# A change to a kernel

A Trainium2 kernel in raw Bass. Each change is traced through the code before it is run; then its result is given, and at the end why.

## The inputs

From the reference program:

~~~python
D_MODEL = 1024
BATCH = 1
SEQ = 256
DEPTH = 1
GRID_W = 64
CTX_LEN = 256
HEAD_DIM = 64
A_HEADS = 4
R_HEADS = 4
R_DK = 64
R_DV = 128
A_QK = A_HEADS * 2 * HEAD_DIM
A_V = A_HEADS * 2 * HEAD_DIM
R_QK = R_HEADS * R_DK
R_V = R_HEADS * R_DV
D_IN = 2 * A_QK + A_V + 2 * R_QK + 2 * R_V
D_MIX = A_V + R_V
Q_BLOCK = 128
RET_CHUNK = 128
ROPE_BASE = 10000.0
N_EXPERTS = 64
N_GROUPS = 8
TOPK_GROUPS = 4
TOP_K = 8
D_EXPERT = D_MODEL // 4
D_SHARED = D_MODEL // 4
ROUTED_SCALE = 2.5
MOE_BLOCK = 128
NORM_EPS = 1e-6
DEPTH_2 = 2
CHUNK = 64
N_EVEN = (DEPTH_2 + 1) // 2
N_ODD = DEPTH_2 // 2
DEEPNORM_ALPHA = (2.0 * DEPTH_2) ** 0.25
DEEPNORM_BETA = (8.0 * DEPTH_2) ** -0.25
D_FF = 2816
N_SUB = 3
LN_EPS = 1e-5
RMS_EPS = 1e-6
NEG_INF = -1e30
A_HEADS_2 = 8
A_HEAD_DIM = 64
A_WIDTH = A_HEADS_2 * A_HEAD_DIM
IDX_HEADS = 8
IDX_DIM = 64
TOPK_MAX = 256
SPARSE_Q_BLOCK = 32
B_HEADS = 4
B_HEAD_DIM = 128
B_WIDTH = B_HEADS * B_HEAD_DIM
CONV_K = 4
EVEN_IN = sum(EVEN_SIZES)
C_HEADS = 16
def setup_inputs(seed=0):
    out = dict(first_inputs(seed))
    for name, value in second_inputs(seed + 1).items():
        if name != "x":
            out[name + "_2"] = value
    return out
def setup_inputs(seed=0):
    import zlib
    import numpy as np
    out = dict(_drawn_inputs(seed))
    spreads = {}
    factors = {'lambda_k1': 8.0,
     'lambda_q2': 8.0,
     'mod_b_2': 3.779,
     'gdn_a_log_2': 8.0,
     'gdn_dt_bias_2': 2.959,
     'gdn_norm_g_2': 8.0,
     'mla_q_norm_g_2': 8.0,
     'mla_kv_norm_g_2': 8.0}
    for name, (base, spread) in spreads.items():
        noise = np.random.default_rng([zlib.crc32(name.encode()), seed]).standard_normal(out[name].shape)
        drawn = base * np.exp(spread * noise) if base else spread * noise
        out[name] = __import__('jax').numpy.asarray(drawn.astype(out[name].dtype))
    for name, factor in factors.items():
        out[name] = (out[name] * factor).astype(out[name].dtype)
    return out
~~~

## The kernel

This version passes the check below. Parts that the changes do not touch are left out, as marked.

~~~python
import math
from contextlib import ExitStack
import numpy as np
import concourse.bass as bass
from concourse import mybir
P = 128
D = 1024
KT = D // P
T = 256
TT = T // P
HALF = 256
N_EXP = 64
# ... lines 13 to 22 left out
C_QK = 96
# ... lines 24 to 36 left out
CAP = 64
N_BASE = N_EXP // 2
N_OVER = 16
N_PAIRS = N_BASE + N_OVER
N_BLOCKS = 2 * N_OVER
CELLS = 5
IN_FLIGHT = 2
PACED = CELLS
LOOKAHEAD = 4
NOWHERE = 1.0e6
FIRST_MODS = 12
DECAY_AT = (2, 4, 6)
SILU_AT = {10: (0,), 11: (1,), 12: (2, 3), 13: (4, 5)}
def pair_order():
    base, over = iter(range(N_BASE)), iter(range(N_BASE, N_PAIRS))
    kinds = "bbbb" + "obb" * 12 + "ob" * 4
    return [next(base) if k == "b" else next(over) for k in kinds]
def chunk_order():
    out = [0, 1]
    base, over = list(range(2, N_BASE // 2)), list(range(N_BASE // 2, N_PAIRS // 2))
    while base or over:
        out += over[:1] + base[:2]
        over, base = over[1:], base[2:]
    return out
HYB_COLS = [0, 256, 512, 768, 1536, 1792, 1024, 1280, 2120, 2376, 2632, 2888, 3144, 3400, 3664, 3920]
PAIRS = pair_order()
CHUNKS = chunk_order()
PARAMS = {}
_at = 0
for _name, _n in [("norm1_g", 8), ("norm2_g", 8), ("final_g", 8), ("c", 8), ("c_ctx", 8), ("c2", 8),
# ... lines 67 to 72 left out
def shape_constants():
    p = np.arange(P)
    ident = np.eye(P, dtype=np.float32)
    ones = np.ones((P, P), np.float32)
    t = np.arange(T)
    inv = (np.float32(10000.0) ** (-np.arange(16, dtype=np.float32) / np.float32(16))).astype(np.float32)
    d = p % 64
    axis, half, f = d // 32, (d % 32) // 16, d % 16
    pos = np.where(axis[:, None] == 0, (t // 64)[None, :], (t % 64)[None, :]).astype(np.float32)
    ang = (pos * inv[f][:, None]).astype(np.float32).astype(np.float64)
    cos, sin = np.cos(ang).astype(np.float32), np.sin(ang).astype(np.float32)
    swap = np.zeros((P, P), np.float32)
# ... lines 85 to 89 left out
    always = np.concatenate([ident, ones, cos, sin, swap], axis=1)
    i = np.arange(T)[None, :]
    fwd, bwd = [], []
    for kt in range(2):
# ... lines 94 to 96 left out
    for kt in range(2):
# ... lines 98 to 102 left out
    dist = np.concatenate(fwd + bwd, axis=1).astype(np.float32)
    dirs = np.concatenate(mf + mb, axis=1).astype(np.float32)
# ... lines 105 to 110 left out
    chunk = np.concatenate(levels + [ii >= jj, ii > jj], axis=1).astype(np.float32)
    rot = np.zeros((P, C_QK + 1), np.float32)
    for q in range(16):
        rot[64 + 16 + q, 64 + q] = -1.0
        rot[64 + q, 64 + 16 + q] = 1.0
        rot[64 + q, C_QK] = inv[q]
        rot[80 + q, C_QK] = inv[q]
    heads = np.zeros((4, 4 * P), np.float32)
    for h in range(4):
        heads[h, h * P:(h + 1) * P] = 1.0
    tok = np.arange(T)
    before = np.concatenate([(kt * P + p)[:, None] < tok[None, :] for kt in range(2)], axis=1).astype(np.float32)
    wide = lambda row: np.broadcast_to(np.asarray(row, np.float32)[None, :], (P, len(row)))
    own = np.stack([8 * p, 8 * (P + p), p + 1, P + p + 1], axis=1).astype(np.float32)
    rows = np.zeros((P, P), np.float32)
    rows[0:N_EXP] = p[0:N_EXP, None] * P + p[None, :] + 1
    moe = np.concatenate([wide(np.arange(1, CAP + 1)), own, wide(CAP * np.arange(N_BLOCKS)), wide(np.arange(N_BLOCKS)),
                          rows], axis=1).astype(np.float32)
    return {"k_before": before, "k_moe": moe, "k_heads": heads, "k_always": always, "k_dist": dist, "k_dirs": dirs, "k_chunk": chunk, "k_rot": rot}
def build(nc, A, out, h2_rows, moe_rows):
    F32 = mybir.dt.float32
    I32 = mybir.dt.int32
    ALU = mybir.AluOpType
    ACT = mybir.ActivationFunctionType
    AX = mybir.AxisListType.X
    ctx = ExitStack()
    with ctx:
        sems = {}
        def S(name):
            if name not in sems:
                sems[name] = ctx.enter_context(nc.semaphore(name))
            return sems[name]
# ... lines 143 to 153 left out
        GW = sb("expert_weight", [P, 2, T])
        RR = sb("rinv", [P, 2 * T])
        MEAN = sb("mean", [P, T])
        K0 = sb("always", [P, 896])
# ... lines 158 to 167 left out
        IDX = sb("moe_index", [P, N_PAIRS, 2], I32)
        EIDX = sb("moe_expert_rows", [P, N_BLOCKS], I32)
        WS = sb("moe_slot_weight", [P, N_PAIRS])
        PS = ctx.enter_context(nc.psum_tensor("ps", [P, 8, 512], F32))
        IDN, ONES = K0[:, 0:128], K0[:, 128:256]
# ... lines 173 to 193 left out
        uses = {}
        def take(name, bank, full=None, free=None):
# ... lines 196 to 213 left out
        def plan(name, bank, full=None, free=None):
            return settle(take(name, bank, full, free))
# ... lines 216 to 222 left out
        for n in range(8):
            load(A["ada_early"][n], SLOT, ("ada_slot_done", n // 2 + 1))
# ... lines 225 to 233 left out
        for n in range(12):
# ... lines 235 to 240 left out
            load(A["w_in"][n], SLOT, rel)
# ... lines 242 to 264 left out
                load(w[n], SLOT, u.full)
        plan_out("wout", A["w_out"])
        plan("ms_second", 0)
        plan("router", 1, free=("router_sigmoid", 1))
        for n in range(4):
            plan(f"h2t{n}", 3 + n)
        plan("sh_gate", 2, free=("hidden_ready", 1))
        plan("sh_up", 0, free=("hidden_ready", 1))
        plan("rank", 1)
        for n in range(4):
            plan(f"sh_y{n}", 3 + n, full=("units_down", 1))
# ... lines 276 to 281 stand in the diff
            plan(f"mx{i}b", 1)
            plan(f"mg{i}", 2 + i % 2)
# ... lines 284 to 289 stand in the diff
        OVER_AT = [i for i in range(N_PAIRS) if PAIRS[i] >= N_BASE]
        NEED = []
        for i in range(N_PAIRS + 1):
            if i in BASE_AT:
                NEED += [(BASE_AT.index(i), "up_a"), (BASE_AT.index(i), "up_b")]
            if i - 1 in BASE_AT:
                NEED.append((BASE_AT.index(i - 1), "down"))
        CELL = {part: n for n, part in enumerate(NEED)}
        def cell(q, part):
            b = 7 + 2 * ((CELL[q, part] + 1) % CELLS)
            return BIG[:, b:b + 2, :]
        def cell_read(n):
            q, part = NEED[n]
            return uses[f"my{BASE_AT[q]}b" if part == "down" else f"mg{BASE_AT[q]}"].full
        def cell_in(n):
            return (f"cell_in{n % CELLS}", 16 * (n // CELLS + 1))
        def back_in(tt, k):
            return (f"back_in{4 * tt + k // 2}", 16)
        posts_needed = {lp: CHUNKS.index(lp // 2) + 1 for lp in range(N_PAIRS)}
        ph = {}
        unit0 = 1
        ffns = 0
        def plan_units(tag, n, gate, up, down):
            nonlocal unit0, ffns
            q = Use()
            q.n, q.unit0, q.L0, q.sum0, q.down0 = n, unit0, len(loads), ffns * (n - 1 + FAST_CHUNKS), ffns * DOWN_CHUNKS
            q.turn0, q.made0 = 4 * ffns, ffns * (n - 1)
            for e in range(n):
                used = ("hidden_ready", unit0 + e + 1)
                a = 4 * (e % 2)
                if e == 0:
# ... lines 321 to 343 left out
        def plan_ffn(tag, l, s):
            plan_units(tag, FFN_UNITS, A["ffn_gate"][2 * l + s], A["ffn_up"][2 * l + s], A["ffn_down"][2 * l + s])
# ... lines 346 to 372 left out
        for n, kind in enumerate(hyb_slots):
# ... lines 374 to 376 left out
            load(A["hyb_in"][n], SLOT, u.full)
        def plan_attn(tag, heads):
            for h in range(heads):
# ... lines 380 to 418 left out
        plan_out("hout", A["hyb_w_out"])
# ... lines 420 to 425 left out
        for n, w in enumerate([256, 256, 160]):
            u = plan(f"ml{n}", n, free=("latent_copied", n + 1))
            load(A[f"mla_in{n}"], KT * w, u.full)
# ... lines 429 to 435 left out
        for n in range(4):
            load(A["mla_q_up"][n], 3 * 384, uses[f"mq{2 * n + 1}"].full)
# ... lines 438 to 443 left out
        for n in range(2):
            load(A["mla_kv_up"][n], 2 * 1024, uses[f"mv{2 * n + 1}"].full)
        plan_attn("mla", 16)
        plan_out("mout", A["mla_w_out"])
# ... lines 448 to 450 left out
        def wait(eng, pair):
            eng.wait_ge(S(pair[0]), pair[1])
        def slot_view(L, width, kt=KT):
# ... lines 454 to 468 left out
        EB = ar(7168, 4, T)
        SD = AXS.rearrange("p (s k) t -> p s k t", s=2)
        ATTM = HID[:, :, :, :].rearrange("p a b t -> p (a b) t")
        RETM = U_IN[:, 4:8, :]
        MSQ = ar(13568, KT, T)
        SEL4 = ar(17664, 4, P)
        DIST = SQ[:, :, :].rearrange("p (a k) t -> p a k t", a=2)
        ADROW = [buf[0:2, a].rearrange("p b t -> p (b t)") for buf in (SIL, HID) for a in range(2)]
        ROWS = ar(0, 2, 8, D)
        H2T = SQ[:, :, :].rearrange("p (t a) n -> p t (a n)", t=2)
# ... lines 479 to 484 stand in the diff
        SH_UP = BIG[:, 2:4, :].rearrange("p a n -> p (a n)").rearrange("p (k g n) -> p k g n", k=KT, g=2)
        SH_DOWN = BIG[:, 4, :].rearrange("p (k n) -> p k n", k=2)
        C_ROW = AACC[:, :, :].rearrange("p a n -> p (a n)")
        C2_EARLY = SIL[:, :, :, :].rearrange("p a b t -> p (a b t)")
        P1 = MEAN[:, 0:4 * N_PAIRS].rearrange("p (l t b) -> p l t b", t=2, b=2)
        DW = K0[:, 256:256 + 12 * N_PAIRS].rearrange("p (l t b c) -> p l t b c", t=2, b=2, c=3)
        OH = [GW[:, :, :].rearrange("p a t -> p (a t)").rearrange("p (q s) -> p q s", s=CAP),
              BC[:, :].rearrange("p (q s) -> p q s", s=CAP)]
        BEFORE = GW
        C_SLOT, C_ROW0, C_TOK, C_J64, C_J = MC[:, 0:64], MC[:, 64:66], MC[:, 66:68], MC[:, 68:100], MC[:, 100:132]
# ... lines 495 to 497 left out
        TAB = PS[:, 7, 0:6 * N_PAIRS].rearrange("p (l c) -> p l c", c=6)
# ... lines 499 to 532 left out
        VV = ar(10752, 2, D)
# ... lines 534 to 588 left out
        y_of = lambda kt: PS[:, 4 + kt // 2, (kt % 2) * T:(kt % 2 + 1) * T]
        pi32 = float(np.float32(math.pi))
# ... lines 591 to 594 left out
        def _(sp):
            for s in range(2):
                sp.dma_start(XS[:, s].rearrange("p k t -> p (k t)"), A["streams"][s]).then_inc(S("streams_in"), 16)
            sp.dma_start(K0[:, :], A["k_always"][:, :]).then_inc(S("always_in"), 16)
            def fetch(L):
                view, n = loads[L]
                if L >= SLOTS:
                    wait(sp, released[L - SLOTS])
                sp.dma_start(WR[:, L % SLOTS, 0:n], view).then_inc(S(f"weights_in{L % SLOTS}"), 16)
# ... lines 604 to 608 left out
            def shared(name, dst, slots):
                for slot in slots:
                    wait(sp, released[18 + slot])
                sp.dma_start(dst, A[name]).then_inc(S(f"{name}_in"), 16)
            def base(q, part, *free):
                n = CELL[q, part]
                if n >= CELLS:
                    wait(sp, cell_read(n - CELLS))
                for f in free:
                    wait(sp, f)
                if n >= PACED:
                    wait(sp, cell_in(n - IN_FLIGHT))
                if part == "down":
                    src = A["exp_down"][2 * q * P:(2 * q + 2) * P, :].rearrange("(e p) n -> p e n", e=2)
                else:
                    expert = 2 * q + (part == "up_b")
                    src = A["exp_up"][expert * P:(expert + 1) * P, :].rearrange("p (a n) -> p a n", a=2)
                sp.dma_start(cell(q, part), src).then_inc(S(cell_in(n)[0]), 16)
            shared("shared_up", BIG[:, 2:4, :].rearrange("p a n -> p (a n)"), (0, 1))
            base(0, "up_a", uses["do3"].full, ("ret_weights", 4))
            base(0, "up_b", uses["ro3"].full)
            base(1, "up_a", ("mix_ready", 1))
            base(1, "up_b")
            shared("shared_down", BIG[:, 4, :], (2,))
            base(0, "down", released[23])
            for n in range(4):
                wait(sp, uses[f"h2t{n}"].free)
            for tt in range(TT):
                sp.dma_start(h2_rows[tt * P:(tt + 1) * P, :], H2T[:, tt, :]).then_inc(S("h2_stored"), 16)
# ... lines 638 to 655 stand in the diff
            fetch_all(ph["ffn1"].L0, FFN_LOADS)
            fetch_all(ph["ffn2"].L0, FFN_LOADS)
            fetch_all(L_MLA, 3)
            fetch_all(L_QUP, 4)
            fetch_all(L_KVUP, 2)
            fetch_all(out_loads["mout"], 4)
            fetch_all(ph["ffn3"].L0, FFN_LOADS)
            for n in range(4):
                sp.wait_ge(S("result_ready"), 2 * n + 2)
                sp.dma_start(out[:, 2 * n:2 * n + 2, :], X[:, 2 * n:2 * n + 2, :]).then_inc(S("out_stored"), 16)
            sp.wait_ge(S("out_stored"), 16 * 4)
        @block.tensor
        def _(pe):
# ... lines 669 to 671 left out
            def open_bank(name):
                u = uses[name]
                if u.prev is not None:
                    wait(pe, u.prev.free)
                return PS[:, u.bank]
            def full(ins, name):
                ins.then_inc(S(uses[name].full[0]), 1)
# ... lines 679 to 696 left out
            for q in range(16):
                if q % 4 == 0:
                    pe.wait_ge(S("ada_row_copied"), q // 4 + 1)
                last = nc.tensor.transpose(b[:, 2 * q:2 * q + 2], ADROW[q // 4][:, (q % 4) * P:(q % 4 + 1) * P],
                                           IDN[0:2, 0:2])
# ... lines 702 to 744 left out
            def diff_scores(u):
# ... lines 746 to 748 left out
                for m in range(2):
                    b = PS[:, uses[f"ds{u}a"].bank + m]
                    full(mm(b[:, :], DQ[64 * m:64 * m + 64, h, qt * P:(qt + 1) * P], DK[64 * m:64 * m + 64, h, :],
                            start=True, stop=True), f"ds{u}" + "ab"[m])
# ... lines 753 to 759 left out
            def diff_turn(u):
                pe.wait_ge(S("diff_weights"), u + 1)
                b = open_bank(f"dt{u}")
                for kb in range(4):
                    last = nc.tensor.transpose(b[:, kb * P:(kb + 1) * P], PR[:, u % 2, 0, kb * P:(kb + 1) * P], IDN)
                full(last, f"dt{u}")
            def ret_scores(h):
# ... lines 767 to 769 left out
                for m in range(2):
# ... lines 771 to 775 left out
                    full(last, f"rs{h}" + "ab"[m])
# ... lines 777 to 860 left out
            for kt in range(KT):
# ... lines 862 to 864 left out
                for tt in range(TT):
# ... lines 866 to 868 left out
            for n in range(4):
                b = open_bank(f"h2t{n}")
                tt, half = n // 2, n % 2
                for q in range(4):
                    last = nc.tensor.transpose(b[:, q * P:(q + 1) * P], U_IN[:, 4 * half + q, tt * P:(tt + 1) * P], IDN)
# ... lines 874 to 887 left out
            for kt in range(TT):
# ... lines 889 to 898 left out
            def table(k):
                pe.wait_ge(S("onehot"), k + 1)
                for a in range(2):
                    lp = 2 * CHUNKS[k] + a
                    for tt in range(TT):
                        last = mm(TAB[:, lp, :], OH[k % 2][:, 4 * a + 2 * tt:4 * a + 2 * tt + 2, :],
# ... lines 905 to 911 left out
            for q, src in enumerate((ROUTE_G, ROUTE_D)):
                for tt in range(TT):
                    last = nc.tensor.transpose(b[0:N_EXP, q * T + tt * P:q * T + (tt + 1) * P], src[:, tt, :], IDN)
            full(last, "ov_a")
            b = open_bank("ov_b")
            for tt in range(TT):
                nc.tensor.transpose(b[0:N_EXP, tt * P:(tt + 1) * P], ROUTE_W[:, tt, :], IDN)
            for q, src in enumerate((OV_BEG, OV_END)):
                last = nc.tensor.transpose(b[0:N_EXP, T + q * P:T + (q + 1) * P], src, IDN)
            full(last, "ov_b")
            pe.wait_ge(S("routed"), CHOSEN)
            for q in range(3):
                for tt in range(TT):
                    mm(OVP[:, q, tt, :], OV_T[:, q, tt * P:(tt + 1) * P], OV_SEL, start=True, stop=True)
            full(mm(OVE, C_EROW, OV_SEL, start=True, stop=True), "ov_p")
            def gather_in(i):
                bs = [open_bank(f"mx{i}{x}") for x in "ab"]
                pe.wait_ge(S(f"rows_in{i % LOOKAHEAD}"), 16 * (i // LOOKAHEAD + 1))
                for k in range(KT):
                    last = nc.tensor.transpose(bs[k // 4][:, (k % 4) * P:(k % 4 + 1) * P], XG[i % LOOKAHEAD][:, k * P:(k + 1) * P], IDN)
                    if k % 4 == 3:
                        full(last, f"mx{i}{'ab'[k // 4]}")
            def gate_up(i):
                b = open_bank(f"mg{i}")
                for x in "ab":
# ... lines 937 to 952 left out
            def hidden_turn(i):
# ... lines 954 to 956 left out
                for m in range(2):
                    last = nc.tensor.transpose(b[:, m * P:(m + 1) * P], h[:, m, :], IDN)
                full(last, f"mh{i}")
            def down(i):
                bs = [open_bank(f"my{i}{y}") for y in "ab"]
# ... lines 962 to 971 left out
                for y in range(2):
# ... lines 973 to 976 left out
                    full(last, f"my{i}{'ab'[y]}")
            gather_in(0)
            for i in range(N_PAIRS):
                gate_up(i)
                if i:
                    hidden_turn(i - 1)
                if i + 1 < N_PAIRS:
                    gather_in(i + 1)
                if i:
                    down(i - 1)
                for k in (2 + 2 * i, 3 + 2 * i):
                    if k < len(CHUNKS):
                        if k % 2 == 0:
# ... lines 990 to 1007 stand in the diff
            def fast(banks, w, sums, turned, src, k0, half, sums_at, first=True, last=True):
                x, y = (PS[:, b, :] for b in banks)
                at = lambda z, r: z[:, r * P:(r + 1) * P]
                block = lambda i, j: w[:, j * half:(j + 1) * half, i * P:(i + 1) * P]
                tok = lambda j, t: src[:, k0 + j * half:k0 + (j + 1) * half, t * P:(t + 1) * P]
                terms = [(at(x, 0), block(0, 0), tok(0, 0)), (at(y, 0), block(0, 1), tok(1, 0)),
                         (at(y, 2), block(1, 1), turned[:, 3]), (at(x, 1), sums[:, 0], turned[:, 0]),
                         (at(x, 3), sums[:, 1], turned[:, 1]), (at(x, 2), sums[:, 2], turned[:, 2]),
                         (at(y, 1), sums[:, 3], tok(1, 1))]
                for n, (dst, a, b) in enumerate(terms):
# ... lines 1018 to 1023 left out
            def units(tag, phase, norm):
# ... lines 1025 to 1048 left out
                def down(p, c):
# ... lines 1050 to 1065 left out
                    else:
                        for kt in range(DOWN_KT[c]):
                            for m in range(2):
                                ins = mm(y_of(6 + m), w[:, kt, m * P:(m + 1) * P], HIDA[:, k0 + kt, :],
# ... lines 1070 to 1101 left out
            def indexer():
# ... lines 1103 to 1108 left out
                for tt in range(TT):
# ... lines 1110 to 1115 left out
                for n in range(8):
                    r = slice(64 * (n % 2), 64 * (n % 2) + 64)
                    b = open_bank(f"ix{n}")
                    for qt in range(TT):
# ... lines 1120 to 1155 left out
            def scores_of(tag, score):
                def scores(h):
                    b = open_bank(f"{tag}_s{h}")
                    for qt in range(TT):
# ... lines 1160 to 1163 left out
            def attention(tag, heads, scores, value, probs, att, beside=None, begun=False):
                k0 = {"dsa": 0, "mla": 8}[tag]
                def product(h):
# ... lines 1167 to 1170 left out
                    for kb in range(TT):
                        last = mm(o[:, (h % 2) * T:(h % 2 + 1) * T], value(h // 2, kb), att[:, h % 2, kb, :],
                                  start=kb == 0, stop=kb == TT - 1)
# ... lines 1174 to 1180 left out
                for h in range(heads):
                    if h + 2 < heads:
# ... lines 1183 to 1185 left out
                    for kb in range(TT):
                        for qt in range(TT):
                            last = nc.tensor.transpose(b[:, kb * T + qt * P:kb * T + (qt + 1) * P],
                                                       probs[:, h % 2, qt, kb * P:(kb + 1) * P], IDN)
# ... lines 1190 to 1194 left out
                product(heads - 1)
# ... lines 1196 to 1214 left out
            for n in range(2, BZ_AT):
                if n == 6:
                    indexer()
                if n == BZ_AT - 1:
# ... lines 1219 to 1222 left out
                    for tt in range(TT):
                        mm(b[0:4, tt * P:(tt + 1) * P], s_g[:, 4 * tt:4 * tt + 4], incl_, start=True, stop=True)
                    for tt in range(TT):
                        last = nc.tensor.transpose(b[0:4, T + tt * P:T + (tt + 1) * P], s_beta[:, 4 * tt:4 * tt + 4], IDN)
# ... lines 1227 to 1233 left out
            for tt in range(TT):
                last = nc.tensor.transpose(b[:, 4 * tt:4 * tt + 4], GRW[:, tt * P:(tt + 1) * P], IDN[0:4, 0:4])
# ... lines 1236 to 1250 left out
            def values_turned(n):
                b = open_bank(f"gd_v{n}")
                for m in range(4):
                    h, tt = 2 * n + m // 2, m % 2
                    last = nc.tensor.transpose(b[:, m * P:(m + 1) * P], QKV[:, 8 + h, tt * P:(tt + 1) * P], IDN)
                full(last, f"gd_v{n}")
            def keys_turned():
                b = open_bank("gd_k0")
                for h in range(4):
                    last = nc.tensor.transpose(b[:, h * P:(h + 1) * P], QKV[:, 4 + h, 0:P], IDN)
                full(last, "gd_k0")
            for n in range(2):
                pe.wait_ge(S("inv_masked"), n + 1)
                b = open_bank(f"gx0_{n}")
                for m in range(4):
                    last = nc.tensor.transpose(b[:, m * P:(m + 1) * P], GOFF[:, 4 * n + m, :], IDN)
# ... lines 1267 to 1378 left out
            for n in range(2):
# ... lines 1380 to 1390 left out
                for tt in range(TT):
# ... lines 1392 to 1409 left out
        def _(act):
# ... lines 1411 to 1413 left out
            def full(name):
                wait(act, uses[name].full)
                return PS[:, uses[name].bank]
            def freed(ins, name):
                ins.then_inc(S(uses[name].free[0]), 1)
            act.dma_start(COLS[:, :], A["cols"]).then_inc(S("cols_in"), 16)
# ... lines 1420 to 1433 left out
            act.dma_start(SQ[:, :, :].rearrange("p a t -> p (a t)"), A["k_dist"][:, :]).then_inc(S("router_in"), 16)
            act.dma_start(RW[:, :, :].rearrange("p k n -> p (k n)"), A["router"]).then_inc(S("router_in"), 16)
            act.dma_start(BEFORE[:, :, :].rearrange("p a n -> p (a n)"), A["k_before"][:, :]).then_inc(S("router_in"), 16)
            act.dma_start(MC[:, :], A["k_moe"][:, :]).then_inc(S("router_in"), 16)
# ... lines 1438 to 1463 left out
            def diff_exp(u):
# ... lines 1465 to 1467 left out
                for m in range(2):
                    b = full(f"ds{u}" + "ab"[m])
# ... lines 1470 to 1538 left out
            def y_copy(i):
                b = full(f"my{i}a")
                if i == 2:
                    act.wait_ge(S("h2_stored"), 32)
                if i >= 4:
                    act.wait_ge(S(f"y_out{i % 4}"), 16 * (i // 4))
                freed(go(YB[i % 4][:, 0:512], b, ACT.Copy), f"my{i}a")
            xt_copy(0)
            for i in range(N_PAIRS):
                silu(i)
                if i + 1 < N_PAIRS:
# ... lines 1550 to 1552 left out
            y_copy(N_PAIRS - 1)
# ... lines 1554 to 1592 left out
            def exps_of(tag, logits, probs):
                def exps(h):
# ... lines 1595 to 1597 left out
                    for qt in range(TT):
# ... lines 1599 to 1636 left out
            def attention(tag, heads, exps, att, beside=None, begun=False):
# ... lines 1638 to 1646 left out
                for h in range(heads):
# ... lines 1648 to 1654 left out
                    if h + 2 < heads:
# ... lines 1656 to 1660 left out
                pair_out(heads // 2 - 1)
# ... lines 1662 to 1718 left out
            for n in range(2):
# ... lines 1720 to 1724 left out
                for tt in range(TT):
# ... lines 1726 to 1732 left out
        def _(pool):
            def spread(dst, src, name):
                pool.dma_start(dst, src.to_broadcast([P] + list(src.shape[1:]))).then_inc(S(name), 16)
            pool.dma_start(SM[:, 0:80], A["spread_small"]).then_inc(S("spread_in"), 16)
            pool.dma_start(BC[:, 0:256], A["spread_lambda"]).then_inc(S("spread_in"), 16)
            pool.dma_start(POSC[:, :], A["position_cols"]).then_inc(S("spread_in"), 16)
            spread(POSI[:, :], A["positions_2"][0:1, :], "spread_in")
            pool.wait_ge(S("ada_slot_done"), 3)
            spread(C_ROW, A["c_row"], "c_row_in")
            def mod_load(key, src):
                slot, k = mod_at[key]
                if k:
                    pool.wait_ge(S(f"mod_used{slot}"), k)
                pool.dma_start(MR[:, slot, :], src).then_inc(S(f"mod_in{slot}"), 16)
            for a in range(ADA_LATE):
                mod_load(("ada", a), A["ada_late"][a])
                if a == 1:
                    pool.wait_ge(S("h_ready"), 2)
                    pool.dma_start(DIRS[:, :, :, :].rearrange("p a b t -> p (a b t)"), A["k_dirs"][:, :]).then_inc(
                        S("dirs_in"), 16)
                    spread(C2_EARLY, A["c2_row"], "dirs_in")
            for m in range(FIRST_MODS):
                mod_load(("first", m), A["mod_w"][0, m])
            def gather(i):
                lp = PAIRS[i]
                pool.wait_ge(S("posted"), posts_needed[lp])
                if i < LOOKAHEAD:
                    pool.wait_ge(S("h2_stored"), 32)
                    wait(pool, uses["ov_b" if i < 2 else "sh_up"].full)
                else:
                    wait(pool, uses[f"mx{i - LOOKAHEAD}b"].full)
                nc.gpsimd.indirect_dma_start(XG[i % LOOKAHEAD], None, h2_rows[:, :],
                                             bass.IndirectOffsetOnAxis(ap=IDX[:, lp, 1:2], axis=0),
                                             bounds_check=T - 1, oob_is_err=False).then_inc(S(f"rows_in{i % LOOKAHEAD}"), 16)
            def overflow(k, kind):
                dst, w = (OVER_UP, A["exp_up"]) if kind == "up" else (OVER_DOWN, A["exp_down"])
# ... lines 1769 to 1773 left out
                        for slot in (3, 4):
                            wait(pool, released[18 + slot])
                else:
                    o = OVER_AT[k - 1]
                    wait(pool, uses[f"mg{o}" if kind == "up" else f"my{o}b"].full)
                for e in range(2):
                    nc.gpsimd.indirect_dma_start(dst[e], None, w,
                                                 bass.IndirectOffsetOnAxis(ap=EIDX[:, 2 * k + e:2 * k + e + 1], axis=0),
                                                 bounds_check=N_EXP * P - 1, oob_is_err=False).then_inc(
                        S(f"over_{kind}"), 16)
            def scatter(i):
                wait(pool, uses[f"my{i}a"].free)
                wait(pool, uses[f"my{i}b"].free)
                nc.gpsimd.indirect_dma_start(moe_rows[:, :], bass.IndirectOffsetOnAxis(ap=IDX[:, PAIRS[i], 0:1], axis=0),
                                             YB[i % 4], None, bounds_check=8 * T - 1, oob_is_err=False).then_inc(
                    S(f"y_out{i % 4}"), 16)
            def mod_loads(tag, a0=0, z=None):
                l, j0, n = MODS[tag]
                for a in range(a0, z or n):
                    mod_load((tag, a), A["mod_w"][l, j0 + a])
            for i in range(LOOKAHEAD):
                gather(i)
            up_turn = {0: 0}
            down_turn = {1: 0}
            for k in range(1, N_OVER):
                up_turn[OVER_AT[k - 1] + 1] = k
                down_turn[OVER_AT[k - 1] + 2] = k
            for i in range(N_PAIRS):
                if i + LOOKAHEAD < N_PAIRS:
                    gather(i + LOOKAHEAD)
                if i in up_turn:
# ... lines 1805 to 1813 stand in the diff
            mod_loads("hyb", 0, 2)
            pool.wait_ge(S("u_ready"), 5)
            nc.gpsimd.memset(CIN[:, :, 0:3], 0.0).then_inc(S("pads_zero"), 1)
            pool.dma_start(IKW[:, :, :].rearrange("p k n -> p (k n)"), A["hyb_ikw"]).then_inc(S("tables_in"), 16)
            pool.dma_start(KCH, A["k_chunk"].rearrange("p (a n) -> p a n", a=9)).then_inc(S("tables_in"), 16)
            pool.dma_start(HSEL[0:4], A["k_heads"].rearrange("p (a n) -> p a n", a=4)).then_inc(S("tables_in"), 16)
            mod_loads("hyb", 2)
            pool.wait_ge(S("u_ready"), 12)
            for tag in ("ffn1", "ffn1_end", "ffn2", "ffn2_end"):
                mod_loads(tag)
            pool.wait_ge(S("u_ready"), 17)
            pool.dma_start(KROT, A["k_rot"][:, :]).then_inc(S("rot_in"), 16)
            mod_loads("mla")
        @block.vector
        def _(dve):
# ... lines 1829 to 1837 left out
            def full(name):
                wait(dve, uses[name].full)
                return PS[:, uses[name].bank]
            def freed(ins, name):
                tell(ins, *uses[name].free)
# ... lines 1843 to 1846 left out
            def ts_(out_, a, s1, op0, s2=None, op1=None):
                if op1 is None:
                    return V.tensor_scalar(out_, a, s1, None, op0)
                return V.tensor_scalar(out_, a, s1, s2, op0, op1)
            def stt(out_, a, s1, b, op0, op1):
                return V.scalar_tensor_tensor(out=out_, in0=a, scalar=s1, in1=b, op0=op0, op1=op1)
# ... lines 1853 to 1866 left out
            def log1p_exp(k):
# ... lines 1868 to 1873 left out
                for c in (15, 13, 11, 9, 7, 5, 3):
                    link(stt(t(5), t(5), 1.0 / c, t(4), AD, M))
                link(stt(t(6), t(5), 1.0, t(3), AD, M))
# ... lines 1877 to 1885 left out
            freed(ts_(RR[:, :], b, 1.0 / D, M, NORM_EPS, AD), "ms_first")
# ... lines 1887 to 1895 left out
            link(stt(MODE[:, 8:16, :], MODE[:, 8:16, :], 1.0, g, AD, M))
# ... lines 1897 to 1903 left out
            tell(stt(s_logg, t(6), -2.0, t(0), M, AD), "logg", 1)
# ... lines 1905 to 1959 left out
            def diff_weigh(u):
# ... lines 1961 to 1965 left out
                tell(stt(PR[:, u % 2, 0, :], PR[:, u % 2, 0, :], s_r[:, k:k + 1], PR[:, u % 2, 1, :], M, AD),
# ... lines 1967 to 1975 left out
            def ret_weigh(h):
# ... lines 1977 to 1980 left out
                tell(stt(flat, PS[:, b0:b0 + 2, :].rearrange("p a n -> p (a n)"), 0.125, flat, M, M), "ret_weights", h + 1)
# ... lines 1982 to 1990 left out
            link(V.tensor_copy(SEL4[0:4], IDN[0:4, 0:4].unsqueeze(2).to_broadcast([4, 4, P])))
# ... lines 1992 to 2021 left out
            for n in range(2):
                b = full(f"ha{n}")
                ins = stt(MIX[:, 2 * n:2 * n + 2, :].rearrange("p a t -> p (a t)"), ATTM[:, 2 * n:2 * n + 2].rearrange("p a t -> p (a t)"),
# ... lines 2025 to 2029 left out
            link(stt(RG, RETM, col("ret_g"), RG, M, M))
# ... lines 2031 to 2042 left out
            def add_products(tag, gate, base, dst):
                for kt in range(KT):
                    if kt % 2 == 0:
                        full(f"{tag}{kt // 2}")
                    ins = stt(dst[:, kt, :], y_of(kt), gate[:, kt:kt + 1], base[:, kt, :], M, AD)
                    if kt % 2:
                        freed(ins, f"{tag}{kt // 2}")
            link(stt(sc2, MODA[:, 16:24], 1.0, col("norm2_g", 0, 8), AD, M))
            add_products("wout", MODA[:, 0:8], X, X)
            def rms(name, eps):
                b = full(name)
                freed(ts_(RR[:, 0:T], b[:, 0:T], 1.0 / D, M, eps, AD), name)
# ... lines 2055 to 2069 left out
            for tt in range(TT):
                V.tensor_copy(DW[:, :, tt, :, 1], C_TOK[:, tt:tt + 1].unsqueeze(1).to_broadcast([P, N_PAIRS, 2]))
            for tt in range(TT):
# ... lines 2073 to 2077 left out
            for tt in range(TT):
# ... lines 2079 to 2084 left out
            for tt in range(TT):
# ... lines 2086 to 2094 left out
            for tt in range(TT):
# ... lines 2096 to 2098 left out
            for tt in range(TT):
# ... lines 2100 to 2102 left out
            for tt in range(TT):
# ... lines 2104 to 2111 left out
            for tt in range(TT):
                ins = stt(P1[:, 0:N_BASE, tt, :], by_pair(pos)[:, :, tt], 1.0, by_pair(ROUTE_X)[:, :, tt], AD, M)
            link(ins)
            def onehot(k):
                if k >= 2:
                    dve.wait_ge(S("table_full"), k - 1)
                lp = 2 * CHUNKS[k]
                want = P1[:, lp:lp + 2].rearrange("p l t b -> p (l t b)").unsqueeze(2).to_broadcast([P, 8, CAP])
                tt_(OH[k % 2], want, over(C_SLOT, 8), ALU.is_equal).then_inc(S("onehot"), 1)
            def post(k):
                dve.wait_ge(S("table_full"), 2 * (k // 2) + 2)
                lps = slice(2 * CHUNKS[k], 2 * CHUNKS[k] + 2)
                away = s_tmp[:, 4 * (k % 2):4 * (k % 2) + 4].rearrange("p (l c) -> p l c", c=2)
                for b in range(2):
                    r = slice(64 * b, 64 * b + 64)
                    got = TAB[r, lps, 3 * b:3 * b + 3]
                    V.tensor_copy(WS[r, lps], got[:, :, 2])
                    ins = ts_(away[r], got[:, :, 0:2], 0.5, ALU.is_lt, NOWHERE, M)
# ... lines 2130 to 2136 stand in the diff
            count = b[:, 128:192]
            link(ts_(OV_N, count, 64.0, ALU.is_gt))
            for c in (128.0, 192.0):
                ins = stt(OV_N, count, c, OV_N, ALU.is_gt, AD)
                if c == 128.0:
                    link(ins)
            freed(ins, "rank")
            link(V.tensor_tensor_scan(OV_END, ONES[:, 0:N_EXP], OV_N, 0.0, M, AD))
            link(tt_(OV_BEG, OV_END, OV_N, SU))
            link(ts_(OV_OFF, OV_BEG, 64.0, M, -64.0, AD))
            link(tt_(ROUTE_G, ROUTE_X, over(OV_OFF, 2), M))
            for tt in range(TT):
# ... lines 2149 to 2155 left out
            tell(stt(OV_SEL, C_J[0:N_EXP], OV_LO, OV_TMP, ALU.is_ge, M), "routed", CHOSEN)
            for kt in range(KT):
                b = full(f"sh_y{kt // 2}")
                ins = stt(X[:, kt, :], b[:, (kt % 2) * T:(kt % 2 + 1) * T], MODA[:, 24 + kt:25 + kt], X[:, kt, :], M, AD)
# ... lines 2160 to 2162 left out
            for tt in range(TT):
# ... lines 2164 to 2168 left out
            link(stt(EIDX[:, :], OVE, -0.75, s_tmp[:, 8:40], AD, AD))
# ... lines 2170 to 2176 left out
            def gated(i):
                dve.wait_ge(S("silu_done"), i + 1)
                b = PS[:, uses[f"mg{i}"].bank]
                done(stt(HID[:, i % 2, 0, :], SIL[:, i % 2, 0, :], WS[:, PAIRS[i]:PAIRS[i] + 1], b[:, HALF:2 * HALF], M, M),
# ... lines 2181 to 2184 left out
            def y_copy(i):
                b = full(f"my{i}b")
                if i == 2:
                    dve.wait_ge(S("h2_stored"), 32)
                if i >= 4:
                    dve.wait_ge(S(f"y_out{i % 4}"), 16 * (i // 4))
                done(V.tensor_copy(YB[i % 4][:, 512:1024], b), f"my{i}b")
            xt_copy(0)
            for i in range(N_PAIRS):
                for k in (2 * i, 2 * i + 1):
                    if i and k < len(CHUNKS):
                        post(k)
                for k in (2 * i + 2, 2 * i + 3):
                    if k < len(CHUNKS):
                        onehot(k)
                if i:
                    ht_copy(i - 1)
                gated(i)
                if i + 1 < N_PAIRS:
                    xt_copy(i + 1)
# ... lines 2205 to 2210 stand in the diff
                block = lambda i, j: w[..., j * half:(j + 1) * half, i * P:(i + 1) * P]
                link(tt_(dst(0), block(1, 0), block(1, 1), AD))
                link(tt_(dst(1), dst(0), block(0, 0), SU))
                tt_(dst(2), block(0, 0), block(1, 0), SU)
                return tt_(dst(3), block(0, 1), dst(1), SU)
            def slot_in(L):
                dve.wait_ge(S(f"weights_in{L % SLOTS}"), 16 * (L // SLOTS + 1))
            def up_weight_sums(tag, e):
                q = ph[tag]
                L = q.L0 + 2 * e
# ... lines 2221 to 2312 left out
            for k in range(0, 8, 2):
                wait(dve, back_in(0, k))
                if k == 0:
                    link(tt_(ROWS[:, 0, 0, :], ROWS[:, 0, 0, :], ROWS[:, 0, 1, :], AD))
                else:
                    link(tt_(ROWS[:, 0, k, :], ROWS[:, 0, k, :], ROWS[:, 0, k + 1, :], AD))
                    link(tt_(ROWS[:, 0, 0, :], ROWS[:, 0, 0, :], ROWS[:, 0, k, :], AD))
# ... lines 2320 to 2355 left out
            def layer_norm(k, tag, ytag):
# ... lines 2357 to 2361 left out
                def product(kt):
                    y = HID[:, 0, kt % 2, :] if ffn and kt < 6 else y_of(kt)
                    return stt(AXS[:, kt, :], y, g1c[:, kt:kt + 1], AXS[:, kt, :], M, AD)
# ... lines 2365 to 2400 left out
                freed(ts_(MEAN[:, :], b[:, 0:T], -1.0 / D, M), f"{tag}_sum")
                link(tt_(RR[:, T:2 * T], MEAN[:, :], MEAN[:, :], M))
                b = full(f"{tag}_sq")
                freed(stt(RR[:, 0:T], b[:, 0:T], 1.0 / D, RR[:, T:2 * T], M, SU), f"{tag}_sq")
# ... lines 2405 to 2427 left out
            def visible(dst):
                for qt in range(TT):
# ... lines 2430 to 2434 left out
            link(ts_(IWAB[:, :, 0:8], IWAB[:, :, 0:8], float(np.float32(IDX_HEADS ** -0.5)), M))
            for n in range(8):
                dve.wait_ge(S("relu_done"), n + 1)
                for qt in range(TT):
# ... lines 2439 to 2441 left out
                    else:
                        ins = stt(SCORE[:, qt, :], r, IWAB[:, qt, n:n + 1], SCORE[:, qt, :], M, AD)
# ... lines 2444 to 2449 left out
            for qt in range(TT):
# ... lines 2451 to 2455 left out
                link(stt(NM[:, qt, :], WORK, -2e38, VIS[:, qt, :], ALU.is_le, M))
            link(ts_(NM, NM, -NEG, M, NEG, AD))
            for qt in range(TT):
# ... lines 2459 to 2468 left out
            link(stt(s_g, t(6), 2.0, s_kd, M, AD))
# ... lines 2470 to 2472 left out
            tell(stt(gv, gv, -1.0, over(s_nega, 2), M, M), "gates", 1)
# ... lines 2474 to 2484 left out
            def alibi(lg, b, h):
                return stt(lg, flat(DISTP), -float(np.float32(2.0 ** (-(h + 1)))), b, M, AD)
            dsa_soft = soft_of("dsa", LOG, alibi)
            for c in range(12):
# ... lines 2489 to 2496 left out
                for k in range(1, 4):
                    ins = stt(QKV[:, c, :], CIN[:, c, k:k + T], col("conv", 12 * k + c), QKV[:, c, :], M, AD)
# ... lines 2499 to 2502 left out
            def delta_beside(h):
# ... lines 2504 to 2530 left out
                if h in (5, 6):
                    for n in range(2 * h - 10, 2 * h - 8):
                        b = full(f"l2s{n}")
                        x = flat(QKV[:, 2 * n:2 * n + 2, :])
                        freed(stt(x, x, float(np.float32(P ** -0.5)), b, M, M) if n < 2 else tt_(x, x, b, M), f"l2s{n}")
            def attention(tag, heads, soft, probs, beside=None, begun=False):
# ... lines 2537 to 2540 left out
                for h in range(heads):
# ... lines 2542 to 2546 left out
                    if h + 2 < heads:
# ... lines 2548 to 2564 left out
            eye = over(IDN, 4)
# ... lines 2566 to 2619 left out
            link(stt(BZ, OT, col("gdn_g"), BZ, M, M))
# ... lines 2621 to 2640 left out
            c3 = float(np.float32(2 * math.pi - c1 - c2))
            link(ts_(NN, ANG, float(np.float32(1 / (2 * math.pi))), M, magic, AD))
            link(ts_(NN, NN, -magic, AD))
            for c in (c1, c2, c3):
                link(stt(ANG, NN, -c, ANG, M, AD))
# ... lines 2646 to 2648 left out
            tell(ts_(MCOS[R96], NN, -1.0, M, float(np.float32(math.pi / 2)), AD), "angles", 1)
# ... lines 2650 to 2656 left out
            for kt in range(3):
                link(stt(CQ[:, kt, :], CQ[:, kt, :], col("q_g", kt), MTMP[:, 0:T], M, M))
            for kt in range(2):
                ins = stt(CKV[:, kt, :], CKV[:, kt, :], col("kv_g", kt), MTMP[:, T:2 * T], M, M)
# ... lines 2661 to 2676 left out
            attention("mla", 16, soft_of("mla", MLOG, lambda lg, b, h: stt(lg, b, float(np.float32(C_QK ** -0.5)), flat(MNM), M, AD)),
# ... lines 2678 to 2694 left out
def layouts(inputs):
# ... lines 2696 to 2707 left out
    out["position_cols"] = g["positions_2"][0].reshape(TT, P).T
    out["c_row"] = g["c"].reshape(1, D)
    out["c2_row"] = g["c_2"].reshape(1, D)
    ada = g["ada_w"][0]
    out["ada_early"] = tiles(ada[:, 0:2 * D], HALF)
    out["ada_late"] = dot_tiles(ada[:, 2 * D:])
# ... lines 2714 to 2723 left out
    out["shared_down"] = by_rows(g["shared_w2"][0], np.arange(D))
# ... lines 2725 to 2741 left out
def kernel(**inputs):
# ... lines 2743 to 2750 left out
    out = nc.dram_tensor("out", (P, KT, T), mybir.dt.float32, kind="ExternalOutput").ap()
    h2_rows = nc.dram_tensor("h2_rows", (T, D), mybir.dt.float32, kind="Internal").ap()
    moe_rows = nc.dram_tensor("moe_rows", (8 * T, D), mybir.dt.float32, kind="Internal").ap()
    build(nc, aps, out, h2_rows, moe_rows)
    r = run_bass_kernel_spmd(nc, [arrays], core_ids=[0])
    return r.results[0]["out"].transpose(2, 1, 0).reshape(1, T, D)
~~~

## The check

Each version is built for the chip and then run in the instruction-level simulator with its race detector on. The run must end, and the outputs must be finite and agree with the reference within bounds. A version can fail by a data race, a semaphore race, a deadlock, NaN or inf, wrong values, a read of memory that it has not written, or a refusal by the build. The simulator fills memory that was never written with NaN and refuses most reads of bytes that still belong to an earlier tile.

## Change 1, to the kernel above

~~~diff
--- before.py
+++ after.py
@@ -276,6 +276,7 @@
         plan("ov_a", 0)
         plan("ov_b", 1)
         plan("ov_p", 7, free=("posted", 3))
+        N_SENT = N_PAIRS - 2
         plan("moe_tab", 7, full=("table_full", len(CHUNKS)), free=("posted", len(CHUNKS)))
         for i in range(N_PAIRS):
             plan(f"mx{i}a", 0)
@@ -284,6 +285,7 @@
             plan(f"mh{i}", 4)
             plan(f"my{i}a", 5)
             plan(f"my{i}b", 6)
+        plan("moe_sel", 0)
         for n in range(4):
             plan(f"moe_r{n}", 4 + n, free=("x_ready", 2) if n == 3 else None)
         BASE_AT = [i for i in range(N_PAIRS) if PAIRS[i] < N_BASE]
@@ -479,6 +481,7 @@
         halves = lambda x: [x[:, 4 * b:4 * b + 4, :].rearrange("p a n -> p (a n)") for b in range(2)]
         XG = halves(AXS) + halves(U_IN)
         XGT = [MIX[:, 4 * b:4 * b + 4, :].rearrange("p a (c n) -> p a c n", c=2) for b in range(2)]
+        SLOT_OF = XG[(N_PAIRS - 3) % LOOKAHEAD][:, 0:2 * T]
         YB = [MR[:, 0, 0:D], MR[:, 0, D:2 * D]] + halves(SQ)
         OVER_UP = [BIG[:, 1 + 2 * e:3 + 2 * e, :].rearrange("p a n -> p (a n)") for e in range(2)]
         OVER_DOWN = [BIG[:, 5 + e, :] for e in range(2)]
@@ -638,18 +641,18 @@
             for q, part in NEED[CELLS:]:
                 base(q, part)
             first_units = ph["ffn0"].L0
+            for b in range(4):
+                sp.wait_ge(S(f"y_out{b}"), 16 * len(range(b, N_SENT, 4)))
+            back = moe_rows.rearrange("(t p k) n -> t p k n", t=2, p=P)
+            for k in range(0, 8, 2):
+                for tt in (1, 0):
+                    sp.dma_start(ROWS[:, tt, k:k + 2, :], back[tt, :, k:k + 2, :]).then_inc(S(back_in(tt, k)[0]), 16)
             for slot in range(SLOTS):
                 o = OVER_AT[-1]
                 last = uses[f"mg{o}"].full if slot < 3 else uses[f"my{o}b"].full if slot < 5 else cell_read(
                     max(n for n in range(len(NEED)) if n % CELLS == 4))
                 wait(sp, last)
                 fetch(first_units + slot)
-            for b in range(4):
-                sp.wait_ge(S(f"y_out{b}"), 16 * N_PAIRS // 4)
-            back = moe_rows.rearrange("(t p k) n -> t p k n", t=2, p=P)
-            for k in range(0, 8, 2):
-                for tt in (1, 0):
-                    sp.dma_start(ROWS[:, tt, k:k + 2, :], back[tt, :, k:k + 2, :]).then_inc(S(back_in(tt, k)[0]), 16)
             fetch_all(first_units + SLOTS, FFN_LOADS - SLOTS)
             fetch_all(L_HYB, 16)
             fetch_all(out_loads["hout"], 4)
@@ -990,18 +993,30 @@
                             pe.wait_ge(S("posted"), k)
                         table(k)
             hidden_turn(N_PAIRS - 1)
+            b = open_bank("moe_sel")
+            last_hot = OH[(len(CHUNKS) - 1) % 2]
+            for q in range(4):
+                last = nc.tensor.transpose(b[:, q * P:(q + 1) * P], last_hot[:, 2 * q:2 * q + 2, :].rearrange("p a s -> p (a s)"), IDN)
+            full(last, "moe_sel")
             down(N_PAIRS - 1)
             for n in range(4):
                 open_bank(f"moe_r{n}")
+            wait(pe, uses["moe_sel"].free)
+            for x in "ab":
+                wait(pe, uses[f"my{N_PAIRS - 1}{x}"].free)
+            for kt in range(KT):
+                for j in range(2):
+                    mm(y_of(kt), YB[(N_SENT + j) % 4][:, kt * P:(kt + 1) * P], SLOT_OF[:, j * T:(j + 1) * T],
+                       start=kt % 2 == 0 and j == 0, stop=False)
             for k in range(0, 8, 2):
                 wait(pe, back_in(1, k))
                 for k in (k, k + 1):
                     for kt in range(KT):
                         mm(y_of(kt)[:, P:2 * P], ROWS[:, 1, k, kt * P:(kt + 1) * P], IDN,
-                           start=k == 0 and kt % 2 == 0, stop=k == 7 and kt % 2 == 1)
+                           start=False, stop=False)
             pe.wait_ge(S("routed"), ADDED)
             for kt in range(KT):
-                last = nc.tensor.transpose(y_of(kt)[:, 0:P], ROWS[:, 0, 0, kt * P:(kt + 1) * P], IDN)
+                last = mm(y_of(kt)[:, 0:P], ROWS[:, 0, 0, kt * P:(kt + 1) * P], IDN, start=False, stop=kt % 2 == 1)
                 if kt % 2:
                     full(last, f"moe_r{kt // 2}")
             squares_sum("ms_third", 6)
@@ -1805,9 +1820,8 @@
                     overflow(up_turn[i], "up")
                 if i in down_turn:
                     overflow(down_turn[i], "down")
-                if i:
+                if 0 < i <= N_SENT:
                     scatter(i - 1)
-            scatter(N_PAIRS - 1)
             pool.wait_ge(S("x_ready"), 2)
             mod_loads("ffn0")
             mod_loads("ffn0_end")
@@ -2130,7 +2144,10 @@
                 link(ins)
                 for b in range(2):
                     r = slice(64 * b, 64 * b + 64)
-                    ins = stt(IDX[r, lps, :], TAB[r, lps, 3 * b:3 * b + 2], -0.75, away[r], AD, AD)
+                    if k < len(CHUNKS) - 1:
+                        ins = stt(IDX[r, lps, :], TAB[r, lps, 3 * b:3 * b + 2], -0.75, away[r], AD, AD)
+                    else:
+                        ins = ts_(IDX[r, lps, 1:2], TAB[r, lps, 3 * b + 1:3 * b + 2], -0.75, AD, 0.0, ALU.max)
                 tell(ins, "posted", k + 1)
             onehot(0)
             onehot(1)
@@ -2205,6 +2222,8 @@
                 if i:
                     y_copy(i - 1)
             ht_copy(N_PAIRS - 1)
+            b = full("moe_sel")
+            freed(V.tensor_copy(SLOT_OF, b), "moe_sel")
             y_copy(N_PAIRS - 1)
             def weight_sums(w, dst):
                 half = w.shape[-2] // 2
~~~

### Trace

1. The hunks in order.
 - Plan: `N_SENT = N_PAIRS - 2`; new use `moe_sel` on PSUM bank 0.
 - Views: `SLOT_OF`, the first 512 columns of one `XG` buffer.
 - sync: the `y_out` waits become per-buffer counts up to `N_SENT`. The `ROWS` loads move ahead of the six first-unit fetches.
 - tensor: four transposes of `last_hot` into bank 0; 16 matmuls of `YB` by `SLOT_OF` into banks 4 to 7; start flags changed; transposes of `ROWS[:,0,0]` become accumulating matmuls.
 - gpsimd: the last two scatters are dropped.
 - vector, `post`: the last chunk writes only column 1 of `IDX`.
 - vector, end of the loop: `SLOT_OF` is copied out of bank 0.

2. Sizes and orders. `N_PAIRS` = 32 + 16 = 48, so `N_SENT` = 46. `pair_order` gives 4 + 36 + 8 letters. Positions 40 to 47 are `obobobob`, after 12 o's and 28 b's. So PAIRS[44] = 46, PAIRS[45] = 30, PAIRS[46] = 47, PAIRS[47] = 31. `chunk_order` starts 0, 1, then seven rounds use overs 16 to 22 and bases 2 to 15, and the eighth round adds 23. `len(CHUNKS)` = 24 and the last chunk is 23, holding lp 46 and 47.

3. `y_out` counts. `len(range(b, 46, 4))` is 12, 12, 11, 11, giving 192, 192, 176, 176. Scatters i = 0..45 go to buffer i % 4 with those counts, so every wait is met. The copies at i = 46 and 47 wait 16 * 11 = 176 on buffers 2 and 3, reached by scatters 42 and 43. In the gpsimd loop `0 < i <= N_SENT` reaches i = 46, giving scatter(45). No deadlock here.

4. Does every scatter still have an index? `post(23)` takes the else arm and writes `IDX[r, lps, 1:2]` for lp 46 and 47. scatter(44) is still issued and reads `IDX[:, PAIRS[44], 0:1]`, that is lp 46, column 0. The only printed write of column 0 is the other arm, for k < 23, which never covers lp 46. That index is unwritten. With `oob_is_err=False`, a NaN bit pattern read as int32 is far above 8*T - 1 and the row would be dropped. So this is a real fault, but it may raise nothing by itself.

5. Do the one-hots match the outputs? `last_hot` = OH[1], holding `4*a + 2*tt + b` for lp 46 (a = 0) and 47 (a = 1). Transposes q = 0, 1 are lp 46 and q = 2, 3 are lp 47. The matmul pairs j = 0: YB[46 % 4 = 2], the output of i = 46 (lp 47), with lp 46's map. j = 1 pairs YB[3], the output of i = 47 (lp 31, experts 62 and 63), with lp 47's map. Both are mismatched. Pair 31's outputs reach the result neither by scatter nor by matmul.

6. What do the `ROWS` loads then read? `back` covers all 8 * T rows of `moe_rows`. Rows for tokens routed to experts 62 and 63 were written by scatter(47), now gone, and no printed line zeroes `moe_rows`. The buffer is `kind="Internal"`. Those rows hold the NaN fill. NaN follows if the run gets that far.

7. Moved `ROWS` loads: what memory do they take? `ROWS = ar(0, 2, 8, D)` is 16384 floats, 65536 B per partition. The definition of `ar` is left out, so its place is bounded by space. An expert's up weights are 1024 * 512 / 128 = 4096 floats, split with a = 2, so a `BIG` row is 2048 floats. Cells reach row 16, so `BIG` has at least 17 rows, 139264 B. `ar(17664, 4, P)` reaches 18176 floats, 72704 B. Together that is 211968 B. `XS`, 16384 B and live, would bring it to 228352 B, above the roughly 208 KiB (212992 B) that the Trainium skill's SBUF page calls usable, before `SQ`, `MIX` or `U_IN`. So the arena must share memory with other buffers, and `BIG` is the only one printed that is large enough to hold it. The slot and cell numbers suggest rows 8 to 16 (9 * 2048 = 18432 ≥ 18176).

8. Which `BIG` rows are still live? `NEED` has 96 entries. n = 92 is (30, down), 93 and 94 are up_a and up_b of 31, 95 is (31, down). `cell` gives b = 7 + 2*((n+1) % 5): n = 93 → rows 15,16; n = 94 → 7,8; n = 95 → 9,10. Rows 1 to 6 hold the overflow weights, last used at i = 46. `ROWS` in rows 8 to 15 touches 8, 9, 10 and 15. Any other run of eight rows also touches a live one, since only 11 to 14 (and 0) are free of these last reads.

9. Does anything order these loads after the reads? Before the change, `y_out` at 192 on all four buffers covered scatter(47), which waits for both copies of `my47`, which follow `down(47)`. The fetch loop's waits on `mg46`, `my46b` and `cell_read` also stood first. Now sync waits only for scatters through 45. scatter(45) waits for `my45a` and `my45b` free, whose producer `down(45)` runs in the tensor loop at i = 46. After it come `gate_up(47)`, `down(46)` and `down(47)`. None of them is behind scatter(45).

10. Does sync's own earlier wait help? `base(31, "down")`, n = 95, waits `cell_read(90)` and `cell_in(93)`, then starts its DMA. Neither wait covers that DMA's completion, nor the read by `down(47)`. The skill's DMA page says that two DMAs on one queue are not ordered. So the `ROWS` load both overwrites rows 9 and 10 beside the cell load and overwrites what `down(47)` reads. The tensor engine reads `cell` data without any edge from or to the `ROWS` DMA. This is a race.

11. Bank 0 for `moe_sel`: the previous use is `mx47a`, freed by the copy of pair 47's rows. Tensor opens it after `hidden_turn(47)`. Vector reads it after `ht_copy(47)` and before `y_copy(47)`, and `down(47)` follows the transposes, so no cycle forms.

12. `SLOT_OF` = XG[45 % 4 = 1]. Its last reader is `gather_in(45)`, earlier on the tensor queue than `moe_sel`, whose `full` vector waits for. No gather beyond i = 45 uses that buffer. This write is ordered.

13. Accumulate flags: y_of(0) starts bank 4 with start true, clearing the bank's written bits. y_of(1) with start false overwrites where the bits are clear. The `ROWS` products then add. By the skill's PSUM page this is sound. Operands are SBUF fp32 with 256 output columns, legal. `YB[2]` and `YB[3]` were filled by the `y_copy` calls, and the `my47` frees close those writes; the in-order copies of pair 46 precede them.

14. Weighing. Four faults stand: an unwritten index for scatter(44), mismatched maps, unwritten `moe_rows` entries giving NaN, and `ROWS` loads unordered with the last expert cells. The index read is first in time, but its NaN fill is probably dropped as out of bounds. The missing ordering exists on every schedule and is met when the `ROWS` loads are issued. The forecast is a failure, most likely reported as a data race, with a read of unwritten memory or NaN as the alternatives.

Verdict before the run: it fails with a data race (chance of passing: 3 in 100).

### Result

The version read memory that it had not written, or went out of bounds.

~~~text
RuntimeError: Attempt to read data for sbuf tensor moe_index (id: 26) accessed memory that's uninitialized
~~~

## Trying a fix

Step 4 found it: `moe_index` is `IDX`, and scatter(44) reads lp 46's column 0, which `post(23)` leaves unwritten; id 26 only identifies that tensor. Column 0 must return. Steps 5, 6 and 8 to 10 name three further faults, mended here too.

~~~diff
--- before.py
+++ after.py
@@ -127,5 +127,6 @@
     moe = np.concatenate([wide(np.arange(1, CAP + 1)), own, wide(CAP * np.arange(N_BLOCKS)), wide(np.arange(N_BLOCKS)),
                           rows], axis=1).astype(np.float32)
-    return {"k_before": before, "k_moe": moe, "k_heads": heads, "k_always": always, "k_dist": dist, "k_dirs": dirs, "k_chunk": chunk, "k_rot": rot}
+    return {"k_before": before, "k_moe": moe, "k_heads": heads, "k_always": always, "k_dist": dist, "k_dirs": dirs, "k_chunk": chunk, "k_rot": rot,
+            "k_zeros": np.zeros((8 * T, D), np.float32)}
 def build(nc, A, out, h2_rows, moe_rows):
     F32 = mybir.dt.float32
@@ -629,4 +630,5 @@
                 sp.dma_start(cell(q, part), src).then_inc(S(cell_in(n)[0]), 16)
             shared("shared_up", BIG[:, 2:4, :].rearrange("p a n -> p (a n)"), (0, 1))
+            sp.dma_start(moe_rows[:, :], A["k_zeros"][:, :]).then_inc(S("always_in"), 16)
             base(0, "up_a", uses["do3"].full, ("ret_weights", 4))
             base(0, "up_b", uses["ro3"].full)
@@ -644,4 +646,5 @@
             for b in range(4):
                 sp.wait_ge(S(f"y_out{b}"), 16 * len(range(b, N_SENT, 4)))
+            wait(sp, cell_read(len(NEED) - 1))
             back = moe_rows.rearrange("(t p k) n -> t p k n", t=2, p=P)
             for k in range(0, 8, 2):
@@ -995,7 +998,9 @@
             hidden_turn(N_PAIRS - 1)
             b = open_bank("moe_sel")
-            last_hot = OH[(len(CHUNKS) - 1) % 2]
             for q in range(4):
-                last = nc.tensor.transpose(b[:, q * P:(q + 1) * P], last_hot[:, 2 * q:2 * q + 2, :].rearrange("p a s -> p (a s)"), IDN)
+                lp = PAIRS[N_SENT + q // 2]
+                at = 4 * (lp % 2) + 2 * (q % 2)
+                hot = OH[CHUNKS.index(lp // 2) % 2]
+                last = nc.tensor.transpose(b[:, q * P:(q + 1) * P], hot[:, at:at + 2, :].rearrange("p a s -> p (a s)"), IDN)
             full(last, "moe_sel")
             down(N_PAIRS - 1)
@@ -1798,4 +1803,6 @@
                         S(f"over_{kind}"), 16)
             def scatter(i):
+                if i == 0:
+                    pool.wait_ge(S("always_in"), 32)
                 wait(pool, uses[f"my{i}a"].free)
                 wait(pool, uses[f"my{i}b"].free)
@@ -2148,4 +2155,5 @@
                         ins = stt(IDX[r, lps, :], TAB[r, lps, 3 * b:3 * b + 2], -0.75, away[r], AD, AD)
                     else:
+                        stt(IDX[r, lps, 0:1], TAB[r, lps, 3 * b:3 * b + 1], -0.75, away[r, :, 0:1], AD, AD)
                         ins = ts_(IDX[r, lps, 1:2], TAB[r, lps, 3 * b + 1:3 * b + 2], -0.75, AD, 0.0, ALU.max)
                 tell(ins, "posted", k + 1)
~~~

Column 0 exists before scatter(44). Chunks 15 and 23 still occupy `OH[0]` and `OH[1]`, so lp 31 and 47 get their own maps. Zeroed `moe_rows` supplies the withheld rows, and the wait for `my47b` orders `ROWS` after the last cells. The zeroing reuses `always_in`, so no semaphore is added; its total of 32 assumes no left-out increment. Left-out reuse of `GW` is the other risk. A pass is likelier than not. Chance of passing: 77 in 100.

The patched version passed the check.

The run confirms the patched version in the check; it was not run on a chip. The patch cures the fault, but no hunk was tested alone. It gives up overlap: every `ROWS` load now waits for `my47b`, although waits per load would likely do. That wait rests on the arena's inferred place, and the 32 on `always_in` guesses at left-out increments. Filling rows 11 to 14 likely needs no added wait.

## Why change 1 failed

The rule that decides is the check's refusal of never-written memory, here as the offset operand of a scatter. Before the change `post` wrote both columns of `IDX` for every chunk, and that protected the read.

A chip would be harmed too (not run): by the code, leftover SBUF bytes become row numbers. Those within `8 * T - 1` overwrite rows of `moe_rows`, and any others drop pair 46's rows.

The trace in hindsight. Step 4 discounted its own finding: it "may raise nothing by itself", because the NaN pattern would fall outside the bounds. That assumed the index is loaded first and judged afterwards, while the check refuses the read itself.

Step 14 repeated this and ranked the race first. `y_out0` needs 192, which includes `scatter(44)`, so on every schedule that read completes before any `ROWS` load is issued.

Step 6 counted only the rows of experts 62 and 63. `scatter(46)`, for lp 47, was dropped too. The last sentence of step 5 is false as well: the matmul with j = 1 does add pair 31's outputs, but by lp 47's map and so at the wrong tokens.

The other named faults are absent from the patched version: the maps match lp 47 and 31, `moe_rows` is zeroed before the first scatter, and the `ROWS` loads wait for `my47b`. None of these faults showed in a run of its own, and the arena's placement is not printed.

To carry over. When a change narrows an index write to some columns, list the pair of each scatter or gather still issued against the pairs whose column is still written. In this check a never-written offset operand of a scatter or gather fails at the read, whatever the bounds check would do with its value.
